# FFN up projection: more precomputed unit heads, and operand and weight low parts formed by accumulating DMA

A Trainium2 kernel in Tile, reviewed for correctness before it was run.

## The reference

~~~python
import jax, jax.numpy as jnp
from jax import lax
import numpy as np
D_MODEL = 1024
BATCH = 1
SEQ = 1024
DEPTH = 1
N_META = 16
GLA_HEADS = 4
GLA_DK = D_MODEL // 2
GLA_DV = D_MODEL
GLA_DKH = GLA_DK // GLA_HEADS
GLA_DVH = GLA_DV // GLA_HEADS
GLA_RANK = 16
GATE_TAU = 16.0
CHUNK = 64
META_PAD = CHUNK - N_META
CONF_CH = D_MODEL
CONF_K = 31
D_FF = 2816
FFN_K = 3
IN_WIDTHS = (GLA_DK, GLA_DK, GLA_DV, GLA_DV, GLA_RANK, 2 * CONF_CH, D_MODEL, D_MODEL)
N_IN = sum(IN_WIDTHS)
RMS_EPS = 1e-6
LN_EPS = 1e-5
kernel_name = "gla_conformer_gated_hybrid_block"
def split_points(widths):
    pts, acc = [], 0
    for w in widths[:-1]:
        acc += w
        pts.append(acc)
    return pts
def rms_norm(x, g):
    xf = x.astype(jnp.float32)
    y = xf * lax.rsqrt(jnp.mean(xf * xf, axis=-1, keepdims=True) + RMS_EPS)
    return (y * g.astype(jnp.float32)).astype(x.dtype)
def layer_norm(x, g, b):
    xf = x.astype(jnp.float32)
    mu = jnp.mean(xf, axis=-1, keepdims=True)
    var = jnp.mean(jnp.square(xf - mu), axis=-1, keepdims=True)
    y = (xf - mu) * lax.rsqrt(var + LN_EPS)
    return (y * g.astype(jnp.float32) + b.astype(jnp.float32)).astype(x.dtype)
def causal_dwconv(x, w, b):
    K, C = w.shape
    out = lax.conv_general_dilated(
        x, w[:, None, :].astype(x.dtype), window_strides=(1,), padding=[(K - 1, 0)],
        dimension_numbers=("NWC", "WIO", "NWC"), feature_group_count=C)
    return out + b.astype(x.dtype)
def gla_chunked(q, k, v, log_a):
    out_dtype = v.dtype
    q, k, v, log_a = (t.astype(jnp.float32) for t in (q, k, v, log_a))
    B, H, T, dk = q.shape
    dv = v.shape[-1]
    n = T // CHUNK
    def to_chunks(t):
        return jnp.moveaxis(t.reshape(B, H, n, CHUNK, t.shape[-1]), 2, 0)
    qc, kc, vc, ac = (to_chunks(t) for t in (q, k, v, log_a))
    mask = jnp.tril(jnp.ones((CHUNK, CHUNK), dtype=bool))[:, :, None]
    def step(S, inp):
        qi, ki, vi, ai = inp
        b = jnp.cumsum(ai, axis=-2)
        b_last = b[..., -1:, :]
        o_inter = jnp.einsum('bhck,bhkv->bhcv', qi * jnp.exp(b), S)
        diff = b[..., :, None, :] - b[..., None, :, :]
        decay = jnp.where(mask, jnp.exp(jnp.where(mask, diff, 0.0)), 0.0)
        scores = jnp.einsum('bhik,bhjk,bhijk->bhij', qi, ki, decay)
        o = o_inter + jnp.einsum('bhij,bhjv->bhiv', scores, vi)
        S_new = S * jnp.exp(b_last)[..., 0, :, None] + jnp.einsum(
            'bhck,bhcv->bhkv', ki * jnp.exp(b_last - b), vi)
        return S_new, o
    S0 = jnp.zeros((B, H, dk, dv), jnp.float32)
    _, oc = lax.scan(step, S0, (qc, kc, vc, ac))
    return jnp.moveaxis(oc, 0, 2).reshape(B, H, T, dv).astype(out_dtype)
def setup_inputs(seed: int = 0) -> dict:
    key = jax.random.key(seed)
    ks = jax.random.split(key, 24)
    nrm = lambda k, shape, s: jax.random.normal(k, shape, jnp.float32) * s
    return {
        "x": nrm(ks[0], (BATCH, SEQ, D_MODEL), 1.0),
        "meta_tokens": nrm(ks[1], (N_META, D_MODEL), 1.0),
        "norm_mix_g": 1.0 + nrm(ks[2], (DEPTH, D_MODEL), 0.02),
        "w_in": nrm(ks[3], (DEPTH, D_MODEL, N_IN), D_MODEL ** -0.5),
        "w_alpha_up": nrm(ks[4], (DEPTH, GLA_RANK, GLA_DK), GLA_RANK ** -0.5),
        "b_alpha": nrm(ks[5], (DEPTH, GLA_DK), 0.1),
        "gla_norm_g": 1.0 + nrm(ks[6], (DEPTH, GLA_DV), 0.02),
        "w_gla_o": nrm(ks[7], (DEPTH, GLA_DV, D_MODEL), GLA_DV ** -0.5),
        "conf_dw_w": nrm(ks[8], (DEPTH, CONF_K, CONF_CH), CONF_K ** -0.5),
        "conf_dw_b": nrm(ks[9], (DEPTH, CONF_CH), 0.02),
        "conf_ln_g": 1.0 + nrm(ks[10], (DEPTH, CONF_CH), 0.02),
        "conf_ln_b": nrm(ks[11], (DEPTH, CONF_CH), 0.02),
        "w_conf_o": nrm(ks[12], (DEPTH, CONF_CH, D_MODEL), CONF_CH ** -0.5),
        "w_out": nrm(ks[13], (DEPTH, D_MODEL, D_MODEL), D_MODEL ** -0.5),
        "norm_ffn_g": 1.0 + nrm(ks[14], (DEPTH, D_MODEL), 0.02),
        "w_up": nrm(ks[15], (DEPTH, D_MODEL, 2 * D_FF), D_MODEL ** -0.5),
        "ffn_dw_w": nrm(ks[16], (DEPTH, FFN_K, D_FF), FFN_K ** -0.5),
        "ffn_dw_b": nrm(ks[17], (DEPTH, D_FF), 0.02),
        "w_down": nrm(ks[18], (DEPTH, D_FF, D_MODEL), D_FF ** -0.5),
        "final_norm_g": 1.0 + nrm(ks[19], (D_MODEL,), 0.02),
    }
def reference(x, meta_tokens, norm_mix_g, w_in, w_alpha_up, b_alpha, gla_norm_g, w_gla_o,
              conf_dw_w, conf_dw_b, conf_ln_g, conf_ln_b, w_conf_o, w_out, norm_ffn_g,
              w_up, ffn_dw_w, ffn_dw_b, w_down, final_norm_g):
    B, S, D = x.shape
    L = S + N_META
    meta = jnp.broadcast_to(meta_tokens[None].astype(x.dtype), (B, N_META, D))
    h = jnp.concatenate([meta, x], axis=1)
    pts = split_points(IN_WIDTHS)
    seq_pad = [(0, 0), (0, 0), (META_PAD, 0), (0, 0)]
    def heads(t):
        return t.reshape(B, L, GLA_HEADS, -1).transpose(0, 2, 1, 3)
    for l in range(DEPTH):
        u = rms_norm(h, norm_mix_g[l])
        proj = u @ w_in[l]
        q, k, v, r, a_lr, c_in, g_gla, g_conf = jnp.split(proj, pts, axis=-1)
        log_a = jax.nn.log_sigmoid(
            (a_lr @ w_alpha_up[l] + b_alpha[l]).astype(jnp.float32)) / GATE_TAU
        qh = jnp.pad(heads(q) * (GLA_DKH ** -0.5), seq_pad)
        kh = jnp.pad(heads(k), seq_pad)
        vh = jnp.pad(heads(v), seq_pad)
        ah = jnp.pad(heads(log_a), seq_pad)
        o = gla_chunked(qh, kh, vh, ah)[:, :, META_PAD:]
        o = rms_norm(o.transpose(0, 2, 1, 3), gla_norm_g[l].reshape(GLA_HEADS, GLA_DVH))
        o = o.reshape(B, L, GLA_DV) * jax.nn.silu(r)
        br_gla = o @ w_gla_o[l]
        c1, c2 = jnp.split(c_in, 2, axis=-1)
        c = c1 * jax.nn.sigmoid(c2)
        c = causal_dwconv(c, conf_dw_w[l], conf_dw_b[l])
        c = layer_norm(c, conf_ln_g[l], conf_ln_b[l])
        br_conf = jax.nn.silu(c) @ w_conf_o[l]
        merged = jax.nn.sigmoid(g_gla) * br_gla + jax.nn.sigmoid(g_conf) * br_conf
        h = h + merged @ w_out[l]
        u = rms_norm(h, norm_ffn_g[l])
        a, bv = jnp.split(u @ w_up[l], 2, axis=-1)
        a = causal_dwconv(a, ffn_dw_w[l], ffn_dw_b[l])
        h = h + (jax.nn.silu(a) * bv) @ w_down[l]
    h = rms_norm(h, final_norm_g)
    return h[:, N_META:]
_drawn_inputs = setup_inputs
def setup_inputs(seed=0):
    import zlib
    import numpy as np
    out = dict(_drawn_inputs(seed))
    spreads = {}
    factors = {'norm_mix_g': 3.497,
     'b_alpha': 3.729,
     'gla_norm_g': 8.0,
     'conf_dw_b': 19.407,
     'conf_ln_g': 59.064,
     'conf_ln_b': 64.0,
     'norm_ffn_g': 12.124,
     'ffn_dw_b': 16.78,
     'final_norm_g': 8.046}
    for name, (base, spread) in spreads.items():
        noise = np.random.default_rng([zlib.crc32(name.encode()), seed]).standard_normal(out[name].shape)
        drawn = base * np.exp(spread * noise) if base else spread * noise
        out[name] = __import__('jax').numpy.asarray(drawn.astype(out[name].dtype))
    for name, factor in factors.items():
        out[name] = (out[name] * factor).astype(out[name].dtype)
    return out
~~~

## The kernel before

This version passed the check below.

Parts that the change does not touch are left out, as marked.

~~~python
from collections import deque
from contextlib import ExitStack
import numpy as np
import concourse.bass as bass
import concourse.tile as tile
from concourse import mybir
from concourse.masks import make_identity
F32 = mybir.dt.float32
F32R = mybir.dt.float32r
U8 = mybir.dt.uint8
AF = mybir.ActivationFunctionType
ALU = mybir.AluOpType
P = 128
D = 1024
KT = D // P
SEQ = 1024
META = 16
L = SEQ + META
T0 = META - 2
LQ = L - T0
HEADS = 4
DVH = 256
CH = 128
NCH = SEQ // CH
TAU = 16.0
CONV_K = 31
DFF = 2816
FT = DFF // P
G = 2
RMS_EPS = 1e-6
LN_EPS = 1e-5
SLOT = 1056
CHUNKS_S = [(0, 256), (256, 392), (648, 392)]
CHUNKS_L = [(0, 348), (348, 346), (694, 346)]
HT = 516
QT = HT // 2
HEADS_UP = 4
CHUNKS_H = [(0, QT), (QT, QT), (HT, QT), (HT + QT, LQ - HT - QT)]
CHUNKS_Q = [(0, 342), (342, 342), (684, 342)]
BANDS = [64, 32, 16]
FINE = [8, 4, 2, 1]
PV = {}
_o = 0
for _n, _w in [("mix_g", KT), ("b_alpha", HEADS), ("gla_g", KT), ("dw_w", KT * CONV_K), ("dw_b", KT),
               ("ln_g", KT), ("ln_b", KT), ("ffn_g", KT), ("fdw_w", FT * 3), ("fdw_b", FT), ("fin_g", KT)]:
    PV[_n] = _o
    _o += _w
NPV = _o
def level_masks():
    m = np.zeros((P, len(FINE), CH), np.float32)
    j, i = np.arange(P)[:, None], np.arange(P)[None, :]
    for n, s in enumerate(FINE):
        m[:, n] = (j // (2 * s) == i // (2 * s)) & (j % (2 * s) < s) & (i % (2 * s) >= s)
    return m.reshape(P, -1)
def build(ctx, tc, xT, w_mix, w_o3, w_up, w_dn, w_au, pvec, masks, outT):
    nc = tc.nc
    V, S, PO, PE = nc.vector, nc.scalar, nc.gpsimd, nc.tensor
    cst = ctx.enter_context(tc.tile_pool(name="cst", bufs=1))
    slots = ctx.enter_context(tc.tile_pool(name="slots", bufs=35))
    wraw = ctx.enter_context(tc.tile_pool(name="wraw", bufs=3))
    wspl = ctx.enter_context(tc.tile_pool(name="wspl", bufs=3))
    sm = ctx.enter_context(tc.tile_pool(name="sm", bufs=2))
    uid = [0]
    banks = {}
    def open_banks(**pools):
        if "stack" in banks:
            banks["stack"].close()
            banks.clear()
        banks["stack"] = ExitStack()
        for name, (bufs, width) in pools.items():
            uid[0] += 1
            pool = tc.tile_pool(name=f"{name}_{uid[0]}", bufs=bufs, space=bass.MemoryType.PSUM)
            banks[name] = (banks["stack"].enter_context(pool), width)
    dr = ctx.enter_context(tc.tile_pool(name="dr", bufs=1, space=bass.MemoryType.DRAM))
    def slot(dt=F32, nm="s"):
        uid[0] += 1
        return slots.tile([P, SLOT], dt, tag="slot", name=f"{nm}_{uid[0]}")
    def bank(name):
        uid[0] += 1
        pool, width = banks[name]
        return pool.tile([P, width], F32, tag=name, name=f"{name}_{uid[0]}")
    def psum():
        return bank("prod")[:, :512] if "prod" in banks else bank("mm")
    def psumg():
        return bank("prod")[:, :512] if "prod" in banks else bank("g")
    open_banks(mm=(4, 512), g=(4, 512))
    def small(shape, tag, dt=F32, bufs=None):
        uid[0] += 1
        return sm.tile(shape, dt, tag=tag, name=f"{tag}_{uid[0]}", bufs=bufs)
    def tmp512():
        return small([P, 516], "t512", bufs=6)
    pv = cst.tile([P, NPV], F32, name="pv")
    ones = cst.tile([P, P], F32, name="ones")
    V.memset(ones, 1.0 / D)
    ident = cst.tile([P, P], F32, name="ident")
    make_identity(nc, ident)
    msk = cst.tile([P, len(FINE) * CH], U8, name="msk")
    Pt = cst.tile([P, SEQ], F32, name="Pt")
    PO.memset(Pt, 0.0)
    wau = cst.tile([P, 512], F32R, name="wau")
    nhalf = cst.tile([P, NCH + 1], F32, name="nhalf")
    V.memset(nhalf, -0.5)
    nba = cst.tile([P, HEADS], F32, name="nba")
    def pcol(name, i):
        return pv[:, PV[name] + i : PV[name] + i + 1]
    epsr = cst.tile([P, 1], F32, name="epsr")
    V.memset(epsr, RMS_EPS)
    epsl = cst.tile([P, 1], F32, name="epsl")
    V.memset(epsl, LN_EPS)
    def exp_ln_tables():
        tc.keep_in_program_order(S.preload_act_table_set("natural_log_exp_and_others"))
    def load_alpha(src):
        with tc.high_priority(offset=10000):
            raw = wraw.tile([P, 1024], F32, tag="raw", name="wr_a")
            hl = wspl.tile([P, 1024], F32R, tag="hi", name="wh_a")
            nc.sync.dma_start(raw, src)
            S.activation(hl, raw, AF.Copy)
            lo, full = (t.rearrange("p (k n) -> p k n", n=P)[:, :, 96:112] for t in (hl, raw))
            V.tensor_tensor(lo, full, lo.bitcast(F32), op=ALU.subtract)
        return hl, None
    def pin(ins):
        if rate["pinned"]:
            tc.keep_in_program_order(ins)
    def load_raw(src):
        uid[0] += 1
        raw = wraw.tile([P, 1024], F32, tag="raw", name=f"wr_{uid[0]}")[:, : src.shape[-1]]
        nc.sync.dma_start(raw, src)
        return raw
    def split_w(raw, eng=None):
        uid[0] += 1
        n = raw.shape[-1]
        hi = wspl.tile([P, 1024], F32R, tag="hi", name=f"wh_{uid[0]}")[:, :n]
        lo = wspl.tile([P, 1024], F32R, tag="lo", name=f"wl_{uid[0]}")[:, :n]
        pin(S.activation(hi, raw, AF.Copy))
        (eng or V).tensor_tensor(lo, raw, hi.bitcast(F32), op=ALU.subtract)
        return hi, lo
    def load_w(src, eng=None, ahead=4000):
        with tc.high_priority(offset=ahead):
            raw = load_raw(src)
            if eng is not PO:
                return split_w(raw, eng)
            uid[0] += 1
            hi = wspl.tile([P, 1024], F32R, tag="hi", name=f"wh_{uid[0]}")
            lo = wspl.tile([P, 1024], F32R, tag="lo", name=f"wl_{uid[0]}")
            pin(S.activation(lo, raw, AF.Copy, scale=-1.0))
            pin(S.activation(hi, raw, AF.Copy))
            nc.gpsimd.dma_start(lo, src, accum_op=ALU.add)
            return hi, lo
    def mm3(out, whi, wlo, pairs, cols, first=True, last=True):
        n = len(pairs)
        c0, c1 = cols
        if wlo is None:
            for k, (wk, (hi, lo)) in enumerate(pairs):
                PE.matmul(out, whi[:, wk], hi[:, c0:c1], start=k == 0, stop=False)
                PE.matmul(out, whi[:, wk], lo[:, c0:c1], start=False, stop=k == n - 1)
            return
        for k, (wk, (hi, lo)) in enumerate(pairs):
            PE.matmul(out, whi[:, wk], hi[:, c0:c1], start=first and k == 0, stop=False)
            PE.matmul(out, whi[:, wk], lo[:, c0:c1], start=False, stop=False)
            PE.matmul(out, wlo[:, wk], hi[:, c0:c1], start=False, stop=last and k == n - 1)
    def operand(t, n=2 * HT, eng=None):
        hi, lo = slot(F32R, "oph"), slot(F32R, "opl")
        split(t[:, :n], hi[:, :n], lo[:, :n], eng)
        return hi, lo
    def block(w, act, chunks, off, evac, mid=None):
        whi, wlo = w
        if mid:
            pts = [psum()[:, :n] for _, n in chunks]
            for k in range(KT):
                for (c0, n), pt in zip(chunks, pts):
                    mm3(pt, whi, wlo, [(slice(k * P, (k + 1) * P), act[k])], (off + c0, off + c0 + n), k == 0, k == KT - 1)
            rate["pinned"] = True
            mid()
            for (c0, n), pt in zip(chunks, pts):
                pin(evac(pt, c0, n))
            rate["pinned"] = False
            return
        pairs = [(slice(k * P, (k + 1) * P), act[k]) for k in range(KT)]
        for c0, n in chunks:
            pt = psum()
            mm3(pt[:, :n], whi, wlo, pairs, (off + c0, off + c0 + n))
            evac(pt[:, :n], c0, n)
            tick()
    def blocks_by_chunk(items, act):
        ws = [next_w() for _ in items]
        for c in range(len(items[0][0])):
            for (whi, wlo), (chunks, off, evac) in zip(ws, items):
                c0, n = chunks[c]
                pairs = [(slice(k * P, (k + 1) * P), act[k]) for k in range(KT)]
                pt = psum()
                mm3(pt[:, :n], whi, wlo, pairs, (off + c0, off + c0 + n))
                evac(pt[:, :n], c0, n)
    def split(src, hi, lo, eng=None):
        pin(S.activation(hi, src, AF.Copy))
        (eng or V).tensor_tensor(lo, src, hi.bitcast(F32), op=ALU.subtract)
    def rsqrt_from(pt, out, n, eps, tmp):
        ms, a, _ = tmp
        V.tensor_scalar(ms, pt, eps, None, op0=ALU.add)
        S.activation(a, ms, AF.Ln)
        S.activation(a, a, AF.Exp, scale=-0.5)
        V.tensor_tensor(out, a, a, op=ALU.mult)
        V.scalar_tensor_tensor(out, out, -0.5, ms, op0=ALU.mult, op1=ALU.mult)
        V.scalar_tensor_tensor(out, out, 1.5, a, op0=ALU.add, op1=ALU.mult)
    def chunk_tmps(n):
        return [tmp512()[:, :n] for i in range(2)] + [None]
    conv_q, gla_q, ln_q = deque(), deque(), deque()
    rate = {"conv": 0.0, "gla": 0.0, "ln": 0.0, "conv_due": 0.0, "gla_due": 0.0, "ln_due": 0.0, "ahead": 10000, "pinned": False}
    def step(q):
        while q:
            if next(q[0], None) is not None:
                return
            q.popleft()
    def tick():
        for name, q in (("gla", gla_q), ("conv", conv_q), ("ln", ln_q)):
            rate[name + "_due"] = min(rate[name + "_due"] + rate[name], 64.0) if q else 0.0
            while rate[name + "_due"] >= 1.0 and q:
                step(q)
                rate[name + "_due"] -= 1.0
    def drain(q):
        while q:
            step(q)
    exp_ln_tables()
    xs = [slot(nm="x") for _ in range(KT)]
    u = [(slot(F32R, "uh"), slot(F32R, "ul")) for _ in range(KT)]
# ... lines 225 to 230 left out
    for c0, n in CHUNKS_S:
        pt = psumg()
        for k in range(0, KT, 2):
# ... lines 234 to 238 left out
            else:
                V.tensor_tensor(sb[:, :n], xb, xb, op=ALU.mult)
            V.tensor_tensor(sa[:, :n], sa[:, :n], sb[:, :n], op=ALU.add)
            PE.matmul(pt[:, :n], ones, sa[:, :n], start=(k == 0), stop=(k == KT - 2))
        rs = tmp512()
        rsqrt_from(pt[:, :n], rs[:, :n], n, RMS_EPS, chunk_tmps(n))
        for k in range(KT):
            xc = xs[k][:, c0 : c0 + n]
            V.scalar_tensor_tensor(xc, xc, pcol("mix_g", k), rs[:, :n], op0=ALU.mult, op1=ALU.mult)
            split(xc, u[k][0][:, c0 : c0 + n], u[k][1][:, c0 : c0 + n], PO if k % 2 else V)
    NB_A, NB_Q, NB_K, NB_V, NB_R, NB_C1, NB_C2, NB_G, NB_H = 0, 1, 5, 9, 17, 25, 33, 41, 49
    order = [NB_A]
# ... lines 251 to 263 left out
    def prefetch(n):
        while wpos[0] < len(seq) and len(wq) < n:
            src = seq[wpos[0]]
            wq.append(load_alpha(src) if src is w_alpha else load_w(src, PO if wpos[0] < 51 else V, rate["ahead"]))
            wpos[0] += 1
    def next_w(ahead=1):
        prefetch(ahead + 1)
        return wq.popleft()
    y_d = [dr.tile([P, LQ], F32, name=f"y_d{i}") for i in range(KT)]
    og_d = [dr.tile([P, LQ], F32, name=f"og_d{i}") for i in range(KT)]
    gg_d = [dr.tile([P, LQ], F32, name=f"gg_d{i}") for i in range(KT)]
    gc_d = [dr.tile([P, LQ], F32, name=f"gc_d{i}") for i in range(KT)]
    a_sb = slot(F32R, "a")
    def ev_a(pt, c0, n):
        sl = slice(c0, c0 + n)
        S.activation(a_sb[:, sl], pt, AF.Copy)
        V.tensor_tensor(a_sb[32:48, sl], pt[32:48], a_sb[32:48, sl].bitcast(F32), op=ALU.subtract)
    def copy_ev(dst, scale=1.0):
        return lambda pt, c0, n: S.activation(dst[:, c0 : c0 + n], pt, AF.Copy, scale=scale)
    q, k = slot(nm="q"), slot(nm="k")
    blocks_by_chunk([(CHUNKS_S, 0, ev_a), ([(max(a - T0, 0), n - (0 if a else T0)) for a, n in CHUNKS_S], T0,
# ... lines 285 to 288 left out
    nc.sync.dma_start(wraw_a[:, :512], w_au)
    pin(S.activation(wau, wraw_a[:, :512], AF.Copy))
    V.tensor_tensor(wau[64:80, :], wraw_a[64:80, :512], wau[64:80, :].bitcast(F32), op=ALU.subtract)
    mraw = slot(nm="mraw")
# ... lines 293 to 296 left out
    def log_alpha(h):
# ... lines 298 to 300 left out
        for c0, n in CHUNKS_L:
            pt = psumg()
            PE.matmul(pt[:, :n], wau[:, h * P : (h + 1) * P], a_sb[:, c0 : c0 + n], start=True, stop=True)
            S.activation(r[:, c0 : c0 + n], pt[:, :n], AF.Relu, bias=nba[:, h : h + 1], scale=-1.0)
            S.activation(l[:, c0 : c0 + n], pt[:, :n], AF.Abs, bias=pcol("b_alpha", h))
        S.activation(l[:, :L], l[:, :L], AF.Exp, scale=-1.0)
        S.activation(l[:, :L], l[:, :L], AF.Ln, bias=1.0)
        for c0, n in [(0, META)] + [(META + i * CH, CH) for i in range(NCH)]:
            V.tensor_tensor_scan(nb[:, c0 : c0 + n], r[:, c0 : c0 + n], l[:, c0 : c0 + n], initial=0.0,
                                 op0=ALU.add, op1=ALU.add)
        return nb
    ysum = slot(nm="ysum")
    def conv(i, c):
        y = slot(nm="y")
        V.tensor_scalar(y[:, :LQ], c[:, 0:LQ], pcol("dw_w", i * CONV_K), pcol("dw_b", i), op0=ALU.mult, op1=ALU.add)
        yield 1
        for j in range(1, CONV_K):
            V.scalar_tensor_tensor(y[:, :LQ], c[:, j : j + LQ], pcol("dw_w", i * CONV_K + j), y[:, :LQ],
                                   op0=ALU.mult, op1=ALU.add)
            yield 1
        nc.sync.dma_start(y_d[i], y[:, :LQ])
        if i == 0:
            PO.tensor_copy(ysum[:, :LQ], y[:, :LQ])
        else:
            PO.tensor_tensor(ysum[:, :LQ], ysum[:, :LQ], y[:, :LQ], op=ALU.add)
        yield 1
    def c_pair(i):
        sg = slot(nm="sg")
        c = slot(nm="c")
        PO.memset(c[:, 0:META], 0.0)
        block(next_w(), u, CHUNKS_L, 0,
              lambda pt, c0, n: S.activation(sg[:, c0 : c0 + n], pt, AF.Sigmoid))
# ... lines 333 to 335 left out
    def gla(h, q, k, vt):
# ... lines 337 to 345 left out
        for d in range(2):
            PE.transpose(pt[:16, d * P : (d + 1) * P], vt[d][:, :META], ident)
        S.activation(vmeta, pt[:16, :DVH], AF.Copy)
        for c2 in range(4):
            pt = psumg()
            for e in range(2):
                for d in range(2):
                    t0 = META + (2 * c2 + e) * CH
                    PE.transpose(pt[:, e * DVH + d * P : e * DVH + (d + 1) * P], vt[d][:, t0 : t0 + CH], ident)
            S.activation(vtok[c2 // 2][:, (c2 % 2) * 512 : (c2 % 2) * 512 + 512], pt, AF.Copy)
            yield 1
        def vc(c):
            return vtok[c // 4][:, (c % 4) * DVH : (c % 4 + 1) * DVH]
        nx3 = nx.rearrange("p (c t) -> p c t", t=CH)
        dec = small([P, NCH], "dec")
        S.activation(dec, nx3[:, :, CH - 1 : CH].rearrange("p c t -> p (c t)"), AF.Exp, scale=-1.0 / TAU)
        kd = slot(nm="kd")
        kd3 = kd[:, :SEQ].rearrange("p (c t) -> p c t", t=CH)
        V.tensor_tensor(kd3, nx3[:, :, CH - 1 : CH].broadcast_to([P, NCH, CH]), nx3, op=ALU.subtract)
        S.activation(kd[:, :SEQ], kd[:, :SEQ], AF.Exp, scale=-1.0 / TAU)
        V.tensor_tensor(kd[:, :SEQ], kd[:, :SEQ], kx, op=ALU.mult)
        km = small([P, 32], "km", bufs=1)
        V.tensor_tensor(km[:, 0:16], nb[:, 15:16].broadcast_to([P, 16]), nb[:, 0:16], op=ALU.subtract)
        V.tensor_tensor(km[:, 16:31], nb[:, 14:15].broadcast_to([P, 15]), nb[:, 0:15], op=ALU.subtract)
        S.activation(km[:, 0:31], km[:, 0:31], AF.Exp, scale=-1.0 / TAU)
        V.tensor_tensor(km[:, 0:16], km[:, 0:16], k[:, 0:16], op=ALU.mult)
        V.tensor_tensor(km[:, 16:31], km[:, 16:31], k[:, 0:15], op=ALU.mult)
# ... lines 373 to 376 left out
        def level(s):
# ... lines 378 to 381 left out
            E = slot(nm="E")
            Ev = E[:, :SEQ].rearrange("p (b t) -> p b t", t=2 * s)
            ref = nv[:, :, s - 1 : s].broadcast_to([P, SEQ // (2 * s), s])
            V.tensor_tensor(Ev[:, :, 0:s], ref, nv[:, :, 0:s], op=ALU.subtract)
            PO.tensor_tensor(Ev[:, :, s : 2 * s], pv_[:, :, s : 2 * s], ref, op=ALU.subtract)
            S.activation(E[:, :SEQ], E[:, :SEQ], AF.Exp, scale=-1.0 / TAU)
            V.tensor_tensor(Ev[:, :, 0:s], Ev[:, :, 0:s], kv[:, :, 0:s], op=ALU.mult)
            PO.tensor_tensor(Ev[:, :, s : 2 * s], Ev[:, :, s : 2 * s], qv[:, :, s : 2 * s], op=ALU.mult)
            return E
        Pc = Pt.rearrange("p (c t) -> p c t", t=CH)
        def band(s, X):
            pt = psumg()
            w = NCH * s
            for c in range(NCH):
                for b in range(64 // s):
                    t0 = c * CH + 2 * s * b
                    PE.matmul(pt[2 * s * b : 2 * s * b + s, c * s : (c + 1) * s], X[:, t0 : t0 + s],
                              X[:, t0 + s : t0 + 2 * s], start=True, stop=True)
            for b in range(64 // s):
                p0 = 2 * s * b
                src = pt[p0 : p0 + s, :w].rearrange("p (c t) -> p c t", t=s)
                dst = Pc[p0 : p0 + s, :, p0 + s : p0 + 2 * s]
                if b % 2:
                    S.activation(dst, src, AF.Copy)
                else:
                    V.tensor_copy(dst, src)
# ... lines 408 to 423 left out
        for c4 in range(2):
            pt = psumg()
            for e in range(4):
                c = c4 * 4 + e
                PE.transpose(pt[:, e * P : (e + 1) * P], kd[:, c * CH : (c + 1) * CH], ident)
            S.activation(kdT[:, c4 * 512 : c4 * 512 + 512], pt, AF.Copy)
            yield 1
        x32 = level(32)
# ... lines 432 to 437 left out
        kmT = small([16, P], "kmT", bufs=1)
        S.activation(kmT, pm[:16, P : 2 * P], AF.Copy)
        yield 1
        band(64, x64)
# ... lines 442 to 462 left out
        qd = slot(nm="qd")
        S.activation(qd[:, :SEQ], np_, AF.Exp, scale=-1.0 / TAU)
        V.memset(qd[:, :SEQ].rearrange("p (c t) -> p c t", t=CH)[:, :, 0:1], 1.0)
        V.tensor_tensor(qd[:, :SEQ], qd[:, :SEQ], qx, op=ALU.mult)
# ... lines 467 to 470 left out
        def advance(c):
            kv_ps = psumg()
            PE.matmul(kv_ps[:, :DVH], kdT[:, c * CH : (c + 1) * CH], vc(c), start=True, stop=True)
            st2 = small([P, DVH], "st", bufs=4)
            V.scalar_tensor_tensor(st2, sts[-1], dec[:, c : c + 1], kv_ps[:, :DVH], op0=ALU.mult, op1=ALU.add)
            sts.append(st2)
        def output(c):
# ... lines 478 to 480 left out
            oc = o[c // 4][:, (c % 4) * DVH : (c % 4 + 1) * DVH]
            S.activation(oc, op[:, :DVH], AF.Copy)
            junk = tmp512()[:, :DVH]
            S.activation(junk, op[:, :DVH], AF.Square, accum_out=ss[:, c : c + 1])
# ... lines 485 to 494 left out
        junk = tmp512()[:, :DVH]
        S.activation(om, om_ps[:2, :DVH], AF.Copy)
        S.activation(junk[:2, :], om, AF.Square, accum_out=ss[:2, NCH : NCH + 1])
        rst = small([P, NCH + 1], "rst")
        V.tensor_scalar(rst, ss, 1.0 / DVH, RMS_EPS, op0=ALU.mult, op1=ALU.add)
        PO.tensor_tensor(rst, rst, nhalf[:, : NCH + 1], op=ALU.pow)
        for c in range(NCH):
            oc = o[c // 4][:, (c % 4) * DVH : (c % 4 + 1) * DVH]
# ... lines 503 to 506 left out
        for d in range(2):
            og = slot(nm="og")
            gcol = pcol("gla_g", 2 * h + d)
            for c4 in range(2):
                pt = psumg()
                for e in range(4):
                    PE.transpose(pt[:, e * P : (e + 1) * P], o[c4][:, e * DVH + d * P : e * DVH + (d + 1) * P], ident)
                S.activation(og[:, 1 + c4 * 512 : 1 + c4 * 512 + 512], pt, AF.Copy, scale=gcol)
            pt = psumg()
            PE.transpose(pt[:, 0:2], om[:, d * P : (d + 1) * P], ident[:2, :2])
            S.activation(og[:, 0 : LQ : LQ - 1], pt[:, 0:2], AF.Copy, scale=gcol)
            ogs[2 * h + d] = og
            yield 1
    ogs = {}
    def r_block(i):
        og = ogs.pop(i)
        sr = slot(nm="sr")
        def ev(pt, c0, n):
            sl = slice(c0, c0 + n)
            S.activation(sr[:, sl], pt, AF.Silu)
            PO.tensor_tensor(og[:, sl], og[:, sl], sr[:, sl], op=ALU.mult)
        block(next_w(), u, CHUNKS_Q, T0, ev)
        nc.sync.dma_start(og_d[i], og[:, :LQ])
# ... lines 530 to 546 left out
    def layer_norm():
# ... lines 548 to 551 left out
        for c0, n in CHUNKS_Q:
            pt = psumg()
            PE.matmul(pt[:, :n], ones, ysum[:, c0 : c0 + n], start=True, stop=True)
            S.activation(m[:, c0 : c0 + n], pt[:, :n], AF.Copy)
        yield 1
        sums = [slot(nm="s2a"), slot(nm="s2b")]
        for i in range(KT):
# ... lines 559 to 562 left out
            else:
                q2 = slot(nm="q2")
                S.activation(q2[:, :LQ], ys[i][:, :LQ], AF.Square)
                (V if i % 2 else PO).tensor_tensor(acc[:, :LQ], acc[:, :LQ], q2[:, :LQ], op=ALU.add)
            yield 1
        exp_ln_tables()
# ... lines 569 to 574 left out
        for i in range(KT):
            V.tensor_tensor(ys[i][:, :LQ], ys[i][:, :LQ], m[:, :LQ], op=ALU.mult)
            S.activation(ys[i][:, :LQ], ys[i][:, :LQ], AF.Silu, bias=pcol("ln_b", i), scale=pcol("ln_g", i))
            yield 1
    def gate_block(dst, mid=None):
# ... lines 580 to 587 left out
    def split_all(raws):
        out = []
        def part(c0, n):
            for j, raw in enumerate(raws):
                if not c0:
                    out.append((slot(F32R, "sh"), slot(F32R, "sl")))
                hi, lo = out[j]
                split(raw[:, c0 : c0 + n], hi[:, c0 : c0 + n], lo[:, c0 : c0 + n])
        def rest():
            for c0, n in CHUNKS_Q[1:]:
# ... lines 598 to 629 left out
    for i in range(KT):
# ... lines 631 to 636 left out
        def ev(pt, c0, n):
            sl = slice(c0, c0 + n)
            d0 = (i % 2) * HT + c0 % HT
            hi, lo = mg[c0 // HT][i // 2]
            V.tensor_tensor(gc[:, sl], pt, gc[:, sl], op=ALU.mult)
            V.tensor_tensor(gc[:, sl], gc[:, sl], br[i][:, sl], op=ALU.add)
            split(gc[:, sl], hi[:, d0 : d0 + n], lo[:, d0 : d0 + n])
        block(next_w(), cfp, CHUNKS_H, 0, ev)
    def pair_cols(t, c0, n):
        return t[:, : 2 * HT].rearrange("p (k t) -> p k t", t=HT)[:, :, c0 : c0 + n]
    h1_d = [dr.tile([P, LQ], F32, name=f"h1_d{i}") for i in range(KT)]
    un = [[], []]
    exp_ln_tables()
    def normalise(hf, hh, chunks, sums):
# ... lines 651 to 658 left out
        for j in (0, 1, 2, 3):
            if width < HT:
                V.memset(pair_cols(un[hf][j], width, HT - width), 0.0)
            for e in range(2):
                V.scalar_tensor_tensor(pair_cols(un[hf][j], 0, width)[:, e], pair_cols(hh[j], 0, width)[:, e],
                                       pcol("ffn_g", 2 * j + e), rs[:, :width], op0=ALU.mult, op1=ALU.mult)
            if hf == 0:
                yield 1
                (B11 if j < 2 else B21).append(operand(un[0][j], eng=PO))
            yield 1
    due, B11, B21 = None, [], []
    for hf in range(2):
        hh = [slot(nm="hh") for _ in range(KT // 2)]
        width = min(HT, LQ - hf * HT)
        for i in range(KT):
            nc.sync.dma_start(pair_cols(hh[i // 2], 0, width)[:, i % 2], xT[i, :, T0 + hf * HT : T0 + hf * HT + width])
        chunks = [(c0 - hf * HT, n) for c0, n in CHUNKS_H[2 * hf : 2 * hf + 2]]
        sums = [tmp512() for _ in chunks]
        for i in range(KT):
            whi, wlo = next_w()
            for c, (c0, n) in enumerate(chunks):
                pt = psum()[:, :n]
                for k in range(KT):
                    a0 = (k % 2) * HT + c0
                    mm3(pt, whi, wlo, [(slice(k * P, (k + 1) * P), mg[hf][k // 2])], (a0, a0 + n), k == 0, k == KT - 1)
                h = pair_cols(hh[i // 2], c0, n)[:, i % 2]
                V.tensor_tensor(h, pt, h, op=ALU.add)
                if i == 0:
                    S.activation(sums[c][:, :n], h, AF.Square)
                else:
                    sq = tmp512()
                    S.activation(sq[:, :n], h, AF.Square)
                    (V if i == KT - 1 else PO).tensor_tensor(sums[c][:, :n], sums[c][:, :n], sq[:, :n], op=ALU.add)
            nc.sync.dma_start(h1_d[i][:, hf * HT : hf * HT + width], pair_cols(hh[i // 2], 0, width)[:, i % 2])
            for _ in range(2 * hf):
                next(due, None)
        due = normalise(hf, hh, chunks, sums)
    act_d = [dr.tile([P, 2 * SEQ], F32, name=f"act_d{j}") for j in range(FT // 2)]
    def unit_weights(f):
        with tc.high_priority(offset=0 if f < 2 else 4000):
            r1, r2 = load_raw(w_up[f]), load_raw(w_up[FT + f])
            w1 = None if f < HEADS_UP else split_w(r1)
            a11, a12, a21, a22 = r1[:, :512], r1[:, 512:], r2[:, :512], r2[:, 512:]
            s1, s2 = Pt[:, 512:], Pt[:, :512]
            PO.tensor_tensor(s1, a21, a22, op=ALU.add)
            PO.tensor_tensor(s2, s1, a11, op=ALU.subtract)
            PO.tensor_tensor(a11, a11, a21, op=ALU.subtract)
            PO.tensor_tensor(a12, a12, s2, op=ALU.subtract)
            if f < HEADS_UP:
                w34, w21 = split_w(r1), split_w(Pt)
            else:
                w21, w34 = split_w(Pt), split_w(r1, PO)
            return w1, w21, w34, split_w(a22)
    def product(w, c0, op):
        pt = bank("prod")
        whi, wlo = w
        for q in range(2):
            for k in range(4):
                hi, lo = op[k // 2]
                a0 = (k % 2) * HT + q * QT
                mm3(pt[:, q * 512 : q * 512 + QT], whi, wlo, [(slice(c0 + k * P, c0 + (k + 1) * P), (hi, lo))],
                    (a0, a0 + QT), k == 0, k == 3)
        return pt.rearrange("p (q t) -> p q t", t=512)[:, :, :QT]
    def halves(t):
        return t.rearrange("p (q t) -> p q t", t=QT)
    def unit_head(w1):
        a = slot(nm="fa")
        p1 = halves(a[:, HT : 2 * HT])
        S.activation(p1, product(w1, 0, B11), AF.Copy)
        V.tensor_tensor(halves(a[:, :HT]), product(w1, 512, B21), p1, op=ALU.add)
        return p1, a
    def unit_products(ws, head):
        w1, w21, w34, w2 = ws
        t2, t3, t4 = (halves(tmp512()[:, :HT]) for _ in range(3))
        b = slot(nm="fb")
        if head:
            p1, a = head
            p3 = product(w34, 512, B22)
            p5 = product(w21, 512, T[1])
            p7 = product(w34, 0, T[3])
            V.tensor_tensor(t2, product(w21, 0, T[2]), p1, op=ALU.add)
        else:
            p1 = halves(tmp512()[:, :HT])
            a = slot(nm="fa")
            S.activation(p1, product(w1, 0, B11), AF.Copy)
            V.tensor_tensor(t2, product(w21, 0, T[2]), p1, op=ALU.add)
            V.tensor_tensor(halves(a[:, :HT]), product(w1, 512, B21), p1, op=ALU.add)
            p5 = product(w21, 512, T[1])
            p3 = p7 = None
        a1, b0, b1 = (halves(t[:, c : c + HT]) for t, c in ((a, HT), (b, 0), (b, HT)))
        V.tensor_tensor(t4, p5, t2, op=ALU.add)
        V.tensor_tensor(t3, p7 if head else product(w34, 0, T[3]), t2, op=ALU.add)
        V.tensor_tensor(b1, p5, t3, op=ALU.add)
        V.tensor_tensor(a1, p3 if head else product(w34, 512, B22), t4, op=ALU.add)
        V.tensor_tensor(b0, product(w2, 0, T[4]), t3, op=ALU.add)
        return a, b, slot(nm="fy")
    def unit_tail(f, a, b, y):
        V.tensor_scalar(y[:, :SEQ], a[:, 0:SEQ], pcol("fdw_w", 3 * f), pcol("fdw_b", f), op0=ALU.mult, op1=ALU.add)
        for j in (1, 2):
            V.scalar_tensor_tensor(y[:, :SEQ], a[:, j : j + SEQ], pcol("fdw_w", 3 * f + j), y[:, :SEQ],
                                   op0=ALU.mult, op1=ALU.add)
        S.activation(y[:, :SEQ], y[:, :SEQ], AF.Silu)
        V.tensor_tensor(y[:, :SEQ], y[:, :SEQ], b[:, 2 : 2 + SEQ], op=ALU.mult)
        (nc.gpsimd if f == FT - 1 else nc.sync).dma_start(act_d[f // 2][:, f % 2 * SEQ : (f % 2 + 1) * SEQ], y[:, :SEQ])
        return y
    heads = [unit_head(load_w(w_up[0]))]
    for _ in due:
        pass
    heads += [unit_head(load_w(w_up[f])) for f in range(1, HEADS_UP)]
    w = slice(0, 2 * HT)
    ws = [unit_weights(0)]
    def minus(eng, out, x, y):
        eng.tensor_tensor(out[:, w], x[:, w], y[:, w], op=ALU.subtract)
    (p0, p1, q0, q1), (r0, r1, t0, t1) = un
    minus(V, p0, r0, p0)
    B22 = [operand(t0)]
    minus(V, p1, r1, p1)
    B22.append(operand(t1))
    minus(PO, r0, t0, r0)
    T = {1: [operand(p0), operand(p1)]}
    minus(PO, r1, t1, r1)
    minus(V, p0, t0, p0)
    minus(V, p1, t1, p1)
    T[3] = [operand(r0), operand(r1, eng=PO)]
    T[2] = [operand(p0), operand(p1, eng=PO)]
    minus(V, q0, q0, p0)
    minus(V, q1, q1, p1)
    T[4] = [operand(q0), operand(q1, eng=PO)]
    ws.append(unit_weights(1))
    for f in range(FT):
        if 0 < f < FT - 1:
            ws.append(unit_weights(f + 1))
        w = ws.pop(0)
        if f == FT - 1:
            heads.append(unit_head(w[0]))
        done = unit_products(w, heads.pop(0) if heads else None)
        if f < FT - 1:
            last_y = unit_tail(f, *done)
    def load_act(hf, j):
        raw = slot(nm="ar")
        src = act_d[j].rearrange("p (e t) -> p e t", t=SEQ)[:, :, hf * 512 : (hf + 1) * 512]
        nc.gpsimd.dma_start(raw[:, :1024].rearrange("p (e t) -> p e t", t=512), src)
        return operand(raw, 1024, PO if hf == 0 and j in (8, 9) else V)
    on_pool = (1, 4)
    pieces = [(0, 8), (8, 16), (16, FT)]
    groups = [(0, 1), (2, 3), (4, 5), (6,), (7,)]
    seq[:] = [w_dn[n][:, a * P : b * P] for _ in range(2) for ns in groups for a, b in pieces for n in ns]
    wpos[0] = len(order)
    seq[:0] = [None] * len(order)
    def finish(hf, c0, cn, h2, pt):
        rs = tmp512()[:, :cn]
        rsqrt_from(pt, rs, cn, RMS_EPS, chunk_tmps(cn))
        yield 1
        for m in range(KT):
            h = h2[m // 2][:, (m % 2) * 512 + c0 : (m % 2) * 512 + c0 + cn]
            if m in on_pool:
                PO.tensor_tensor(h, h, rs, op=ALU.mult)
            else:
                V.scalar_tensor_tensor(h, h, pcol("fin_g", m), rs, op0=ALU.mult, op1=ALU.mult)
            if m % 2:
                t0 = hf * 512 + c0
                src = h2[m // 2][:, :1024].rearrange("p (e t) -> p e t", t=512)[:, :, c0 : c0 + cn]
                (nc.sync if m % 4 == 1 else nc.scalar).dma_start(
                    outT[m - 1 : m + 1, :, t0 : t0 + cn].rearrange("e p t -> p e t"), src)
            yield 1
    rate["ahead"], rate["pinned"] = 0, True
    acts = []
    for j in range(FT // 2):
        if j == FT // 2 - 1:
            hi, lo = slot(F32R, "oph"), slot(F32R, "opl")
            for e, y in enumerate((last_y, unit_tail(FT - 1, *done))):
                h = slice(e * 512, (e + 1) * 512)
                split(y[:, :512], hi[:, h], lo[:, h])
            acts.append((hi, lo))
            break
        acts.append(load_act(0, j))
        if j in (1, 5, 9):
            prefetch(len(wq) + 1)
    open_banks(mm=(4, 512), g=(4, 512))
    due = iter(())
    exp_ln_tables()
    for hf in range(2):
        if hf:
            acts = [load_act(hf, j) for j in range(FT // 2)]
        h2 = [slot(nm="h2") for _ in range(KT // 2)]
        chunks = [(0, 256), (256, 256)] if hf else [(0, 512)]
        stats = [psumg()[:, :cn] for _, cn in chunks]
        odd = [None] * len(chunks)
# ... lines 847 to 853 left out
        def collect(pt, n, c0, cn):
            h = column(n)
            V.tensor_tensor(h[:, c0 : c0 + cn], pt, h[:, c0 : c0 + cn], op=ALU.add)
            for c, (s0, sn) in enumerate(chunks):
                if c0 <= s0 and s0 + sn <= c0 + cn:
# ... lines 859 to 862 left out
                    else:
                        if n < 6:
                            V.tensor_tensor(sq, sq, odd[c], op=ALU.add)
                        PE.matmul(stats[c], ones, sq, start=n == 1, stop=n == KT - 1)
            if n in on_pool:
                S.activation(h, h, AF.Copy, scale=pcol("fin_g", n))
        for ns in groups:
            for n in ns:
# ... lines 871 to 900 left out
def kernel(**inputs):
# ... lines 902 to 913 left out
    w_o3 = np.concatenate([blocks(f("w_gla_o")), blocks(f("w_conf_o")), blocks(f("w_out"))], axis=0)
    w_up = blocks(f("w_up"))
    w_dn = blocks(f("w_down"))
    cols = lambda v: v.reshape(-1, P).T
    taps = lambda w: w.T.reshape(-1, P, w.shape[0]).transpose(1, 0, 2).reshape(P, -1)
    pvec = np.concatenate([
        cols(f("norm_mix_g")), cols(f("b_alpha")), cols(f("gla_norm_g")), taps(f("conf_dw_w")), cols(f("conf_dw_b")),
        cols(f("conf_ln_g")), cols(f("conf_ln_b")), cols(f("norm_ffn_g")), taps(f("ffn_dw_w")), cols(f("ffn_dw_b")),
        cols(a["final_norm_g"])], axis=1)
    arrays = {"xT": xT, "w_mix": w_mix, "w_o3": w_o3, "w_up": w_up, "w_dn": w_dn, "w_au": w_au,
              "pvec": pvec, "masks": level_masks()}
    arrays = {k: np.ascontiguousarray(v) for k, v in arrays.items()}
    nc = bacc.Bacc("TRN2", target_bir_lowering=False, num_devices=1)
    args = [nc.dram_tensor(f"in_{k}", v.shape, mybir.dt.from_np(v.dtype), kind="ExternalInput").ap()
            for k, v in arrays.items()]
    outT = nc.dram_tensor("outT", (KT, P, SEQ), F32, kind="ExternalOutput").ap()
# ... lines 930 to 935 left out
~~~

## The change

The change shortens the stretch between the second normalisation and the steady FFN loop. Six units instead of four get their B11 and B21 products before the other Strassen-type operands are ready, so the tensor engine has work while those are formed. The low halves of the head weights and of the T[2], T[3] and T[4] operands are now made by writing the negated rounded value and letting a GpSimd DMA add the exact value. The in-place differences for r0 and r1 move from GpSimd to the vector engine.

~~~diff
--- before.py
+++ after.py
@@ -33,9 +33,9 @@
 CHUNKS_S = [(0, 256), (256, 392), (648, 392)]
 CHUNKS_L = [(0, 348), (348, 346), (694, 346)]
 HT = 516
 QT = HT // 2
-HEADS_UP = 4
+HEADS_UP = 6
 CHUNKS_H = [(0, QT), (QT, QT), (HT, QT), (HT + QT, LQ - HT - QT)]
 CHUNKS_Q = [(0, 342), (342, 342), (684, 342)]
 BANDS = [64, 32, 16]
 FINE = [8, 4, 2, 1]
@@ -160,8 +160,14 @@
             PE.matmul(out, wlo[:, wk], hi[:, c0:c1], start=False, stop=last and k == n - 1)
     def operand(t, n=2 * HT, eng=None):
         hi, lo = slot(F32R, "oph"), slot(F32R, "opl")
         split(t[:, :n], hi[:, :n], lo[:, :n], eng)
+        return hi, lo
+    def operand_by_dma(t, n=2 * HT):
+        hi, lo = slot(F32R, "oph"), slot(F32R, "opl")
+        S.activation(hi[:, :n], t[:, :n], AF.Copy)
+        S.activation(lo[:, :n], t[:, :n], AF.Copy, scale=-1.0)
+        nc.gpsimd.dma_start(lo[:, :n], t[:, :n], accum_op=ALU.add)
         return hi, lo
     def block(w, act, chunks, off, evac, mid=None):
         whi, wlo = w
         if mid:
@@ -760,12 +766,12 @@
         S.activation(y[:, :SEQ], y[:, :SEQ], AF.Silu)
         V.tensor_tensor(y[:, :SEQ], y[:, :SEQ], b[:, 2 : 2 + SEQ], op=ALU.mult)
         (nc.gpsimd if f == FT - 1 else nc.sync).dma_start(act_d[f // 2][:, f % 2 * SEQ : (f % 2 + 1) * SEQ], y[:, :SEQ])
         return y
-    heads = [unit_head(load_w(w_up[0]))]
+    heads = [unit_head(load_w(w_up[0], PO))]
     for _ in due:
         pass
-    heads += [unit_head(load_w(w_up[f])) for f in range(1, HEADS_UP)]
+    heads += [unit_head(load_w(w_up[f], PO)) for f in range(1, HEADS_UP)]
     w = slice(0, 2 * HT)
     ws = [unit_weights(0)]
     def minus(eng, out, x, y):
         eng.tensor_tensor(out[:, w], x[:, w], y[:, w], op=ALU.subtract)
@@ -773,18 +779,18 @@
     minus(V, p0, r0, p0)
     B22 = [operand(t0)]
     minus(V, p1, r1, p1)
     B22.append(operand(t1))
-    minus(PO, r0, t0, r0)
     T = {1: [operand(p0), operand(p1)]}
-    minus(PO, r1, t1, r1)
+    minus(V, r0, t0, r0)
+    minus(V, r1, t1, r1)
+    T[3] = [operand_by_dma(r0), operand_by_dma(r1)]
     minus(V, p0, t0, p0)
     minus(V, p1, t1, p1)
-    T[3] = [operand(r0), operand(r1, eng=PO)]
-    T[2] = [operand(p0), operand(p1, eng=PO)]
+    T[2] = [operand_by_dma(p0), operand_by_dma(p1)]
     minus(V, q0, q0, p0)
     minus(V, q1, q1, p1)
-    T[4] = [operand(q0), operand(q1, eng=PO)]
+    T[4] = [operand_by_dma(q0), operand_by_dma(q1)]
     ws.append(unit_weights(1))
     for f in range(FT):
         if 0 < f < FT - 1:
             ws.append(unit_weights(f + 1))
~~~

## The check

The check is the build for the chip, then a run in the instruction-level simulator with its race detector on. The run must end, and the outputs must be finite and agree with the reference within bounds. The ways it can end:

A. it passes
B. a data race: two accesses to the same memory (SBUF, PSUM or DRAM) that nothing orders, a PSUM bank conflict among them
C. a semaphore race: a wait that different increments can meet, or an increment or clear that is not ordered with a wait and can change what the wait sees
D. deadlock or hang: instructions wait on each other for ever, whether the build finds the cycle, the simulator stops, or the run times out
E. NaN or inf turns up in an output or on the way
F. wrong values: finite, but they differ from the reference by more than the check allows
G. a read of memory that was never written or still holds another tile's data, or an access out of bounds
H. the build refuses the kernel: no space, an operand or instruction that the hardware rules do not allow, or a check of the builder such as low-precision accumulation
I. the chip stops the program with an error

## The review, before the run

**Slots (least trusted).** Every `slot()` shares `tag="slot"` in a pool with `bufs=35`, and the change leaves that number alone. The live set when the loop over `f` begins is as follows.

- B11, B21, B22, T[1], T[2], T[3] and T[4] each hold two operands of one `oph` and one `opl`, which makes 7 × 4 = 28 slots.
- None of these can be released early. Every unit reads B22 and T[1] to T[4]. Units without a prepared head, and the late `unit_head(w[0])` at `FT - 1`, read B11 and B21.
- Each `unit_head` holds one `fa` until its own unit's tail. `HEADS_UP = 6` makes that 6 slots, for a total of 34.

Setup fits. Before T[4], 24 operand slots, 6 heads and q0, q1 give 32. `operand_by_dma(q0)` brings it to 34. Releasing q0 leaves 33, and the pair for q1 brings it to 35. Releasing q1 leaves 34, with every `un` tile gone.

Unit 0 then takes `b = slot(nm="fb")`, first written by `V.tensor_tensor(b1, p5, t3, op=ALU.add)`. That is slot 35. `unit_tail` next first-writes `fy` in `V.tensor_scalar(y[:, :SEQ], a[:, 0:SEQ], ...)`, which needs a 36th slot.

Possible sources of a release:
- `fa` of unit 0 is read by that same write and by the two taps after it.
- `fb` of unit 0 is read by the final multiply into `y`, so it waits for `y`.
- `fa` of units 1 to 5 waits for later units, whose own `fb` comes after this `fy` in first-write order.
- The 28 operands are read up to the last units.

Each holder waits on `y` directly or through later units, so the wait is circular. Reordering does not help: the heads' first writes come before the T operands in the code, and `fb` comes before `fy`. With `HEADS_UP = 4` the same sum is 28 + 4 + 2 = 34. Five heads would give exactly 35.

**Accumulating DMA in `operand_by_dma`.** `lo` is written by `S.activation(..., scale=-1.0)` and then read and rewritten by `nc.gpsimd.dma_start(..., accum_op=ALU.add)`. Both accesses are to tracked tiles, so the DMA waits for the activation and the matmuls wait for the DMA. The Trainium skill's "DMA: Bandwidth & Descriptors" ties accumulating and casting DMAs to GpSimd, and this one is issued there. Each destination element is named once.

**Source overwritten while the DMA reads it.** r0 and r1 are not written after T[3]. After T[2], p0 and p1 are only read, by `minus(V, q0, q0, p0)`. q0 and q1 are final before T[4]. T[1], whose source is overwritten later by `minus(V, p0, t0, p0)`, still uses `operand`, and its reads are tracked.

**Order of differences.** r becomes t − r before T[3]. p becomes t − p only after T[1] has been read, and q uses the new p. The values match the earlier version.

**Numerics.** Rounding −x and adding x gives x − hi, rounded to F32R, as in the existing `load_w(..., PO)` path. Safe.

**Weights.** `load_w(w_up[f], PO)` sees a 1024-wide source, which matches its full-width tiles. Units 4 and 5 get `w1 = None` and a head, since `heads.pop(0)` serves units 0 to 5. Later units split `w1`. The indexing is consistent.

**PSUM and small tiles.** `product`, `bank("prod")`, `tmp512` and the three `wspl` buffers are used per unit as before. No bank or start/stop flag changes.

**Uninitialised reads.** `hi` and `lo` are written over all `2 * HT` columns that the products use. Safe.

The operands are sound, but the slot budget is one short at the first `fy`. The build should find this when it schedules and allocates.

Chances: A 5%, B 1%, C 1%, D 88%, E 0.5%, F 1.5%, G 1%, H 1.5%, I 0.5%.

Forecast: D

## The result

The version deadlocked.

~~~text
DeadlockException: Deadlock detected!
Tile fy_1155_10781 (needed by I-10782, InstTensorScalarPtr from kernel.py::762) is waiting for a slot of tag 'slot' of pool 'slots' (bufs=35); all of that tag's slots are held by fa_1077_10162, fa_1093_10259, fa_1098_10319, fa_1103_10379, fa_1108_10439, fa_1113_10499, fb_1149_10649, oph_1033_9738, oph_1041_9809, oph_1049_9880, oph_1057_9951, oph_1121_10573, oph_1123_10578, oph_1125_10582, oph_1127_10586, oph_1129_10592, oph_1131_10597, oph_1133_10604, oph_1135_10609, oph_1137_10616, oph_1139_10621, opl_1034_9739, opl_1042_9810, opl_1050_9881, opl_1058_9952, opl_1122_10574, opl_1124_10579, opl_ [cut]
Tile wh_1173_10958 (needed by I-10960, InstActivation from kernel.py::134) is waiting for a slot of tag 'hi' of pool 'wspl' (bufs=3); all of that tag's slots are held by wh_1158_10796, wh_1159_10800, wh_1160_10804.
Tile wr_1187_11114 (needed by I-11115, InstDMACopy from kernel.py::127) is waiting for a slot of tag 'raw' of pool 'wraw' (bufs=3); all of that tag's slots are held by wr_1171_10950, wr_1172_10952, wr_1186_11112.
Tile prod_1182_11024 (needed by I-11025, InstMatmult from kernel.py::158) is waiting for a slot of tag 'prod' of pool 'prod_817' (bufs=4); all of that tag's slots are held by prod_1166_10837, prod_1169_10917, prod_1180_10974, prod_1181_10999.
If the tiles on a line above must be live at the same time, raise bufs= for their tag or give some of them another tag.
  line 936, in kernel: with tile.TileContext(nc) as tc, ExitStack() as ctx:
~~~

## The repair

A later version passed the same check. Against the failing version:

~~~diff
--- before.py
+++ after.py
@@ -28,19 +28,19 @@
 FT = DFF // P
 G = 2
 RMS_EPS = 1e-6
 LN_EPS = 1e-5
 SLOT = 1056
 CHUNKS_S = [(0, 256), (256, 392), (648, 392)]
 CHUNKS_L = [(0, 348), (348, 346), (694, 346)]
 HT = 516
 QT = HT // 2
-HEADS_UP = 6
+HEADS_UP = 5
 CHUNKS_H = [(0, QT), (QT, QT), (HT, QT), (HT + QT, LQ - HT - QT)]
 CHUNKS_Q = [(0, 342), (342, 342), (684, 342)]
 BANDS = [64, 32, 16]
 FINE = [8, 4, 2, 1]
 PV = {}
 _o = 0
 for _n, _w in [("mix_g", KT), ("b_alpha", HEADS), ("gla_g", KT), ("dw_w", KT * CONV_K), ("dw_b", KT),
                ("ln_g", KT), ("ln_b", KT), ("ffn_g", KT), ("fdw_w", FT * 3), ("fdw_b", FT), ("fin_g", KT)]:
     PV[_n] = _o
~~~

## Why

**The lines at fault.** `HEADS_UP = 6` meets `slots = ctx.enter_context(tc.tile_pool(name="slots", bufs=35))`. Every `slot()` shares `tag="slot"`, so operands, prepared heads and each unit's `fa`, `fb` and `fy` draw on the same 35 slots.

**What is held when the loop starts.** In code order, these come before the first trip:
- B11 and B21 each hold two `oph`/`opl` pairs, which is 8 slots.
- The six `unit_head` calls each hold one `fa`, which is 6 slots.
- B22, T[1], T[3], T[2] and T[4] hold ten pairs, which is 20 slots.

That makes 34. The `un` tiles are no longer live by then.

**The waiter.** On trip `f = 0`, `unit_products` first-writes `fb`, which is slot 35. Then `unit_tail` runs `V.tensor_scalar(y[:, :SEQ], a[:, 0:SEQ], ...)`, the first write of `fy`, and needs a 36th.

The name counter confirms the trip. After the pair for q1 (1139, 1140), `unit_weights(1)` takes 1141 to 1145. Three `tmp512` tiles take 1146 to 1148, `fb` takes 1149, five products take 1150 to 1154, and `fy` takes 1155. The message says `fy_1155_10781` waits. It names six `fa`, `fb_1149_10649` and fourteen `oph` as holders, and the remaining 14 must be the `opl` of a list that is cut.

**Why no holder can release.** All holders come before `fy_1155` in code.
- Unit 0's `fa` and `fb` are still to be read by the tail that begins with the blocked write.
- The `fa` of units 1 to 5 are last read in their own tails. Those tails come after `fy_1155` and need later `fb` and `fy` tiles of the same tag.
- The 28 operand tiles are read by products through the last units. Those units also need later slots.

So `fy_1155` waits for slots whose releases lie behind `fy_1155`.

**The other three lines follow from this.** By the same counter, 1158 to 1160 are the weight splits of `unit_weights(2)`, traced on trip 1. `wh_1173` and `wr_1171`, `wr_1172` belong to `unit_weights(3)` on trip 2, and `wr_1186`, `wr_1187` to `unit_weights(4)` on trip 3.

`prod_1166` and `prod_1169` are products of trip 1 that `b1` and `b0` read. Writing these needs `fb_1164`, which comes after `fy_1155`. `prod_1182` on trip 2 queues behind them, and the weight tiles queue behind trip 2's products. Raising `wspl`, `wraw` or the PSUM count would leave the first wait in place.

**The repair.** The only changed line is `HEADS_UP = 5`. The sum becomes 28 + 5 + 1 + 1 = 35, so `fy` of trip 0 gets a slot. That tail then frees its `fa` and `fb`, and later trips start with fewer heads. This cures the shortage rather than hiding it, but it leaves no spare slot at trip 0.

`operand_by_dma`, the `load_w(..., PO)` calls and the moved `minus` lines all stay in the passing version. They are not the cause; `operand_by_dma` takes the same two slots as `operand`.

**Not settled.** Whether `bufs=36` would fit in SBUF and let six heads pass is not run.

## On a chip

No program reached a chip: the tool raised the deadlock during the build, on leaving the TileContext. If a schedule were issued with these same slot waits, it could not advance past `fy` of trip 0; that is inferred from the code, and nothing shown ran it.

## The review in hindsight

The review was right, and the deciding step was to add lifetimes across the whole shared tag instead of looking only at the new function. It took 28 operand slots that are read up to the last units, added one `fa` per head, and then walked trip 0 in first-write order: "That is slot 35", followed by `fy` as the 36th.

It also checked the sum for the two smaller head counts. Four heads gave 34, and it stated that five would give exactly 35. The repair uses five and passes.

Asking, holder by holder, what would release each slot turned a shortage into a proven circular wait. The message names the same waiter and holders, as far as its cut list goes.

The one thin spot is "Setup fits", which is counted only from T[4] on. The earlier count was not worked out: when T[3] is formed, B11/B21, six heads, eight `un` tiles, B22, T[1] and T[3] come to 8 + 6 + 8 + 4 + 4 + 4 = 34, if each `un` tile is one slot (its allocation is not among the printed lines). That still fits, so the conclusion stood.

## What to carry to other kernels

When a change raises how many results are prepared ahead, list every tile that shares the pool tag and stays live until the last consumer, add the prepared results, then add the temporaries of the first consumer in first-write order. If the total exceeds `bufs`, ask of each holder whether its last reader can run without the waiting tile and without any later tile of the same tag; if none can, the build will deadlock. In a message with several waiting tags, find the wait whose holders cannot move without it, because the other lines may only be queues behind it.
